# A change to a kernel

A Trainium2 kernel in Tile for eight cores. Each change is traced through the code before it is run; then its result is given, and at the end why.

## The inputs

From the reference program:

~~~python
D_MODEL = 1024
BATCH = 1
SEQ = 1024
DEPTH = 1
N_META = 16
GRID_W = 64
NA_WIN_ROWS = 8
NA_WIN_COLS = 16
NA_HEADS = 8
NA_HEAD_DIM = 64
NA_WIDTH = NA_HEADS * NA_HEAD_DIM
GLA_HEADS = 4
GLA_DK = 64
GLA_DV = 128
GLA_KW = GLA_HEADS * GLA_DK
GLA_VW = GLA_HEADS * GLA_DV
GLA_GATE_RANK = 16
GLA_GATE_TAU = 16.0
GLA_CHUNK = 64
MIX_WIDTH = NA_WIDTH + GLA_VW
IN_COLS = 3 * NA_WIDTH + 2 * GLA_KW + 2 * GLA_VW + 2 * GLA_GATE_RANK
D_FF = 2816
CONV_W = 3
RMS_EPS = 1e-6
kernel_name = 'hybrid_na_gla_convffn_encoder'
_drawn_inputs = setup_float32
def setup_float32(seed: int = 0) -> dict:
    key = jax.random.key(0)
    ks = jax.random.split(key, 20)
    f32 = jnp.float32
    def nrm(k, shape, scale):
        return jax.random.normal(k, shape, f32) * scale
    def gain(k, shape):
        return 1.0 + 0.1 * jax.random.normal(k, shape, f32)
    return {
        'x': nrm(ks[0], (BATCH, SEQ, D_MODEL), 1.0),
        'meta_tokens': nrm(ks[1], (N_META, D_MODEL), 1.0),
        'norm_mix_pre': gain(ks[2], (DEPTH, D_MODEL)),
        'w_in': nrm(ks[3], (DEPTH, D_MODEL, IN_COLS), D_MODEL ** -0.5),
        'na_rel_bias': nrm(ks[4], (DEPTH, NA_HEADS, 2 * NA_WIN_ROWS - 1, 2 * NA_WIN_COLS - 1), 0.5),
        'na_out_gain': gain(ks[5], (DEPTH, NA_WIDTH)),
        'gla_gate_up_fwd': nrm(ks[6], (DEPTH, GLA_GATE_RANK, GLA_KW), GLA_GATE_RANK ** -0.5),
        'gla_gate_bias_fwd': nrm(ks[7], (DEPTH, GLA_KW), 0.5),
        'gla_gate_up_bwd': nrm(ks[8], (DEPTH, GLA_GATE_RANK, GLA_KW), GLA_GATE_RANK ** -0.5),
        'gla_gate_bias_bwd': nrm(ks[9], (DEPTH, GLA_KW), 0.5),
        'gla_out_gain': gain(ks[10], (DEPTH, GLA_DV)),
        'w_o': nrm(ks[11], (DEPTH, MIX_WIDTH, D_MODEL), MIX_WIDTH ** -0.5),
        'norm_mix_post': gain(ks[12], (DEPTH, D_MODEL)),
        'norm_ffn_pre': gain(ks[13], (DEPTH, D_MODEL)),
        'w_ffn_in': nrm(ks[14], (DEPTH, D_MODEL, 2 * D_FF), D_MODEL ** -0.5),
        'ffn_conv_w': nrm(ks[15], (DEPTH, CONV_W, 2 * D_FF), CONV_W ** -0.5),
        'ffn_conv_b': nrm(ks[16], (DEPTH, 2 * D_FF), 0.02),
        'w_ffn_out': nrm(ks[17], (DEPTH, D_FF, D_MODEL), D_FF ** -0.5),
        'norm_ffn_post': gain(ks[18], (DEPTH, D_MODEL)),
    }
def setup_float32(seed=0):
    import zlib
    import numpy as np
    out = dict(_drawn_inputs(seed))
    spreads = {}
    factors = {'ffn_conv_b': 3.481}
    for name, (base, spread) in spreads.items():
        noise = np.random.default_rng([zlib.crc32(name.encode()), seed]).standard_normal(out[name].shape)
        drawn = base * np.exp(spread * noise) if base else spread * noise
        out[name] = __import__('jax').numpy.asarray(drawn.astype(out[name].dtype))
    for name, factor in factors.items():
        out[name] = (out[name] * factor).astype(out[name].dtype)
    return out
def setup_inputs():
    return {k: jnp.asarray(v).astype(jnp.bfloat16) for k, v in setup_float32(0).items()}
~~~

## The kernel

This version passes the check below. Parts that the changes do not touch are left out, as marked.

~~~python
import numpy as np
import ml_dtypes
from concourse import mybir
import concourse.bass as bass
from concourse.libnrt import ArmIdentity
from concourse.replica_groups import get_dma_mask_from_physical
BF = mybir.dt.bfloat16
F32 = mybir.dt.float32
U8 = mybir.dt.uint8
A = mybir.ActivationFunctionType
OP = mybir.AluOpType
AX = mybir.AxisListType
RANKS = ("core_a", "core_b", "hbm")
PAIRS = ("core_a", "core_b")
EPS = 1e-6
NEG = -1e30
LNEXP = "natural_log_exp_and_others"
ALL = [list(range(8))]
def input_shard_spec():
    return {
        "na_rel_bias": (None, RANKS, None, None),
        "gla_gate_up_fwd": (None, None, PAIRS),
        "gla_gate_bias_fwd": (None, PAIRS),
        "gla_gate_up_bwd": (None, None, PAIRS),
        "gla_gate_bias_bwd": (None, PAIRS),
    }
def _constants():
    c = np.zeros((128, 256), np.float32)
    c[:, 0:128] = np.eye(128)
    c[64:128, 128:192] = np.eye(64)
    c[64:128, 192:256] = np.eye(64)
    return c.astype(ml_dtypes.bfloat16)
def _halo_pick():
    h = np.zeros((16, 8, 2), np.float32)
    for r in range(8):
        h[r, r, 0] = 1.0
        h[8 + r, r, 1] = 1.0
    return h.reshape(16, 16).astype(ml_dtypes.bfloat16)
def _upper():
    m = np.zeros((128, 8, 64), np.uint8)
    for p in range(128):
        m[p, :, : p % 64] = 1
    return m.reshape(128, 512)
def kernel(tc, ins, outs):
    nc = tc.nc
    V, S, G, PE, SP = nc.vector, nc.scalar, nc.gpsimd, nc.tensor, nc.sync
    PS = bass.MemoryType.PSUM
    SYNC = mybir.DependencyInfo(mybir.DependencyClass.Sync, mybir.DependencyReason.DATA)
# ... lines 49 to 55 left out
    def apx(a, pattern):
        return bass.AP(a.tensor, a.offset, [list(a.ap[0])] + pattern)
    keep = tc.alloc_tile_pool(name="keep", bufs=1)
    psp = tc.alloc_tile_pool(name="psp", bufs=1, space=PS)
    xp = tc.alloc_tile_pool(name="xp", bufs=1, side="right")
    dram = tc.alloc_tile_pool(name="dr", bufs=1, space=bass.MemoryType.DRAM)
    att = tc.alloc_tile_pool(name="att", bufs=1)
    def big(shape=(128, 512), dt=F32, name="big"):
        return psp.tile(list(shape), dt, name=name, tag="big", bufs=3)
    def sps(name="S"):
        return psp.tile([128, 512], F32, name=name, tag="S", bufs=2)
    def trp(shape, dt=BF, name="trp"):
        return psp.tile(list(shape), dt, name=name, tag="tr", bufs=2)
    def sm(shape, dt=F32, name="sm"):
        return psp.tile(list(shape), dt, name=name, tag="sm", bufs=1)
    ET = mybir.EngineType
# ... lines 72 to 76 left out
    cst = keep.tile([128, 256], BF, name="cst")
    xt = [xp.tile([128, 1024], BF, name=f"xt{t}", tag="xt", bufs=6) for t in range(8)]
    mt = xp.tile([16, 1024], BF, name="mt")
    wA = xp.tile([128, 8, 512], BF, name="wA")
    stA = xp.tile([8, 128], BF, name="stA")
    stB = xp.tile([73, 128], BF, name="stB")
    stC = xp.tile([128, 128], BF, name="stC")
    S.dma_start(out=stA[:], in_=ins["norm_mix_pre"][0].rearrange("(a b) -> a b", b=128))
    S.dma_start(out=cst[:], in_=cst_d[:, :])
    S.dma_start(out=xt[0][:], in_=x[0:128, :])
    S.dma_start(out=mt[:], in_=meta[:, :])
    S.preload_act_table_set(LNEXP)
    ident = cst[:, 0:128]
    dup = cst[64:128, 128:256]
# ... lines 91 to 104 left out
    ones = keep.tile([128, 512], BF, name="ones")
    V.memset(ones[:], 1.0)
    eps = keep.tile([128, 1], F32, name="eps")
    V.memset(eps[:], EPS)
    one = keep.tile([128, 1], F32, name="one")
    V.memset(one[:], 1.0)
    rrow = att.tile([1, 512], BF, name="rrow", tag="rr", bufs=1)
    V.memset(rrow[:], 0.0)
    up = att.tile([33, 128], BF, name="up")
# ... lines 114 to 116 left out
    tp = att.tile([16, 482], BF, name="tp")
    ta = att.tile([16, 3, 23, 32], BF, name="ta")
    V.memset(ta[:], 0.0)
    cand = xp.tile([16, 1024], BF, name="cand")
    V.memset(cand[:], 0.0)
    uT = xp.tile([128, 8, 1040], BF, name="uT")
    fA = att.tile([128, 1088], BF, name="fA")
    fB = att.tile([128, 1088], BF, name="fB")
    fC = att.tile([128, 1088], BF, name="fC")
    fG = att.tile([128, 1088], BF, name="fG")
    qn = att.tile([64, 4, 16, 16], BF, name="qn")
    for f_ in (fA, fB, fC):
        V.memset(f_[:, 0:48], 0.0)
    zT = att.tile([33, 2 + 17 * 66], BF, name="zT")
# ... lines 131 to 135 left out
    sg = att.tile([128, 2], F32, name="sg")
# ... lines 137 to 140 left out
    Dm = att.tile([128, 64, 17], F32, name="Dm")
    V.memset(Dm[:, :, 0:1], 0.0)
    Tr = att.tile([128, 64, 17], F32, name="Tr")
    V.memset(Tr[:, :, 0:1], 0.0)
    Pt = [att.tile([128, 512], BF, name=f"P{i}") for i in range(3)]
    for i in range(3):
        V.memset(Pt[i][:, 400:512], 0.0)
    pay = att.tile([128, 8, 130], BF, name="pay")
    gpay = att.tile([128, 8, 130], BF, name="gpay")
    V.memset(pay[:, 7, 129:130], 0.0)
    V.memset(gpay[64:128, 7, 129:130], 0.0)
    At = att.tile([128, 9, 128], BF, name="At")
    V.memset(At[:], 0.0)
    rst = att.tile([128, 9, 66], BF, name="rst")
    V.memset(rst[:], 1.0)
    V.memset(rst[:, :, 0:1], 0.0)
    R = att.tile([128, 512], BF, name="R", tag="rr", bufs=1)
# ... lines 158 to 173 left out
    ball = att.tile([128, 2, 3, 12, 32], BF, name="ball")
    def sel(o, i, pat, base, cm):
        G.affine_select(o, i, pattern=pat, compare_op=OP.is_ge, fill=NEG, base=base, channel_multiplier=cm)
    def win(off):
        a_ = tp[:, off:off + 1]
        return bass.AP(a_.tensor, a_.offset, [list(a_.ap[0]), [31, 15], [1, 32]])
# ... lines 180 to 186 left out
    xo = xp.tile([128, 1024], BF, name="xo")
    pick = xp.tile([16, 2], BF, name="pick")
# ... lines 189 to 193 left out
    upm = att.tile([128, 512], U8, name="upm")
    G.dma_start(out=upm[:], in_=up_d[:, :])
    wo = keep.tile([128, 8, 1024], BF, name="wo")
    tav = ta[:]
    for rb in range(2):
        for ir in range(8):
            src = bass.AP(tav.tensor, tav.offset + 32 * (11 - 4 * rb - ir), [list(tav.ap[0]), [736, 3], [1, 384]])
            SP.dma_start(out=ball[16 * ir:16 * ir + 16, rb].rearrange("p t a b -> p t (a b)"), in_=src)
    for q in range(2):
        SP.dma_start(out=wo[0:64, 4 * q:4 * q + 4, :], in_=w_o[256 * q:256 * q + 256, :].rearrange("(s p) n -> p s n", p=64))
        SP.dma_start(out=wo[64:128, 4 * q:4 * q + 4, :], in_=w_o[512 + 256 * q:768 + 256 * q, :].rearrange("(s p) n -> p s n", p=64))
    gpost = keep.tile([128, 1024], BF, name="gpost")
    gp = ins["norm_ffn_post"][0]
    G.dma_start(out=gpost[:], in_=bass.AP(gp.tensor, gp.offset, [[0, 128], [1, 1024]]))
    NKEEP = 7
    wf = [keep.tile([128, 8, 2, 256], BF, name=f"wf{g}") if g < NKEEP else None for g in range(11)]
    def load_wf(g):
        for hf in range(2):
            SP.dma_start(out=wf[g][:, :, hf, :], in_=w_fi[:, :, 2816 * hf + 256 * g:2816 * hf + 256 * g + 256])
    load_wf(0)
    def row_masks(rb):
        lo, hi = (79, -80) if rb == 0 else (15, -16)
        b_ = ball[:, rb]
        sel(b_[:, :, 0:4, :], b_[:, :, 0:4, :], [[0, 3], [16, 4], [0, 32]], lo, -1)
        sel(b_[:, :, 8:12, :], b_[:, :, 8:12, :], [[0, 3], [-16, 4], [0, 32]], hi, 1)
    for g in range(1, 4):
        load_wf(g)
    def load_wf_half(g, hf):
        return SP.dma_start(out=wf[g][:, :, hf, :], in_=w_fi[:, :, 2816 * hf + 256 * g:2816 * hf + 256 * g + 256])
    vec = keep.tile([128, 73], F32, name="vec")
    vecC = keep.tile([128, 128], F32, name="vecC")
    gpre = keep.tile([128, 8], BF, name="gpre")
    gpre8 = keep.tile([128, 8], BF, name="gpre8")
    g_mix, g_fpre, g_wo = 0, 8, 16
    def col(i):
        return vec[:, i:i + 1]
    gbias = vec[:, 72:73]
    def tap(i, b):
        r = 44 * i + b
        return vecC[:, r:r + 1] if r < 128 else vec[:, 68 + r - 128:69 + r - 128]
    rs = {}
    def warm(n, nm="w"):
        ps = big(name="warm" + nm)
        for i in range(n):
            PE.matmul(ps[:], lhsT=ones[:, 0:128], rhs=ones[:], start=(i == 0), stop=(i == n - 1))
    ss = xp.tile([128, 9], F32, name="ss")
    V.memset(ss[:, 0:1], 0.0)
    def squares(tile_, p, c):
        junk = xp.tile([128, 1024], BF, name="junk", tag="junk", bufs=1)
        S.activation(junk[0:p, :], tile_[0:p, :], A.Square, accum_out=ss[0:p, c:c + 1])
    def rstds(a, b):
        S.activation(ss[:, a:b], ss[:, a:b], A.Ln, bias=eps[:, 0:1], scale=1.0 / 1024)
        S.activation(ss[:, a:b], ss[:, a:b], A.Exp, scale=-0.5)
    def scaled(tile_, p, c):
        xs = xp.tile([128, 1024], BF, name="xs", tag="xs", bufs=2)
        V.tensor_scalar(xs[0:p, :], tile_[0:p, :], ss[0:p, c:c + 1], None, OP.mult)
        return xs
    def flip(src, p):
        ps = trp([128, 8, 128], BF, "xtp")
        for kk in range(8):
            PE.transpose(ps[:, kk, 0:p], src[0:p, 128 * kk:128 * kk + 128], ident[0:p, 0:p])
        return ps
    def flipped(ps, p, c0):
        V.tensor_copy(uT[:, :, c0:c0 + p], ps[:, :, 0:p])
    def scale_w(c0, w, g_=None):
        V.tensor_tensor(wA[:, :, c0:c0 + w], wA[:, :, c0:c0 + w], apx((g_ or gpre)[:], [[1, 8], [0, w]]), OP.mult)
    def rstd_diag():
        d = []
        for t in range(4):
            dg = xp.tile([128, 128], BF, name="dg", tag="dg", bufs=4)
            V.tensor_scalar(dg[:], ident, ss[:, t + 1:t + 2], None, OP.mult)
            d.append(dg)
        return d
    def rstd_cols(d):
        ps = big(name="Rp")
        for t in range(4):
            PE.matmul(ps[:, 128 * t:128 * t + 128], lhsT=ones[:, 0:128], rhs=d[t][:], start=True, stop=True)
        S.activation(R[:], ps[:], A.Copy)
    def proj(h, b, mid=None):
        c0, d0 = 16 + 512 * h, 64 + 512 * h
        ps = big(name=f"pj{b}")
        for k in range(8):
            if k == 4 and mid:
                mid()
            PE.matmul(ps[:], lhsT=wA[:, k, 128 * b:128 * b + 128], rhs=uT[:, k, c0:c0 + 512], start=(k == 0), stop=(k == 7))
        return ps
    def proj_out(h, b, ps):
        d0 = 64 + 512 * h
        d = slice(d0, d0 + 512)
        if b == 0:
            zo = zv[0:32, 1 + 8 * h:9 + 8 * h, 1:65]
            if h == 0:
                V.tensor_tensor(fG[:, d], ps[:], R[:], OP.mult)
                G.tensor_copy(zo, fG[0:32, d].rearrange("p (n j) -> p n j", j=64))
            else:
                S.activation(zo, ps[0:32, :].rearrange("p (n j) -> p n j", j=64), A.Copy)
                S.activation(fG[64:128, d], ps[64:128, :], A.Copy)
            G.tensor_scalar(fG[64:128, d], fG[64:128, d], -80.0, None, OP.max)
        elif b == 1:
            if h == 0:
                V.tensor_tensor(fA[:, d], ps[:], R[:], OP.mult)
            else:
                S.activation(fA[:, d], ps[:], A.Copy)
            G.tensor_copy(qn[:, :, 8 * h:8 * h + 8, :].rearrange("p b r c -> p r b c"), fA[0:64, d].rearrange("p (r b c) -> p r b c", b=4, c=16))
        else:
            f_ = fB if b == 2 else fC
            if h == 0:
                V.tensor_tensor(f_[:, d], ps[:], R[:], OP.mult)
            elif b == 2:
                V.tensor_copy(f_[:, d], ps[:])
            else:
                S.activation(f_[:, d], ps[:], A.Copy)
    def proj_meta():
        ps = sm([128, 4, 16], name="pjm")
        for b in range(4):
            for k in range(8):
                PE.matmul(ps[:, b, :], lhsT=wA[:, k, 128 * b:128 * b + 128], rhs=uT[:, k, 0:16], start=(k == 0), stop=(k == 7))
        d = slice(48, 64)
        S.activation(zv[0:32, 0, 49:65], ps[0:32, 0, :], A.Copy)
        S.activation(fA[:, d], ps[:, 1, :], A.Copy)
        S.activation(fB[:, d], ps[:, 2, :], A.Copy)
        S.activation(fC[:, d], ps[:, 3, :], A.Copy)
        S.activation(fG[64:128, d], ps[64:128, 0, :], A.Copy)
        G.tensor_scalar(fG[64:128, d], fG[64:128, d], -80.0, None, OP.max)
    eT = att.tile([128, 17], F32, name="eT")
    q1 = att.tile([128, 17, 64], BF, name="q1")
    k1 = att.tile([128, 17, 64], BF, name="k1")
    k1f = k1[:].rearrange("p n j -> p (n j)")
    vt = att.tile([128, 9, 64], BF, name="vt")
    kt = att.tile([128, 9, 128], BF, name="kt")
    def pr(n):
        return (8, 64) if n == 0 else ((n - 1) // 2, 64 * ((n - 1) % 2))
    gt = {}
    HN = ((0, 9), (9, 17))
    def gp_(name, dt=F32):
        return att.tile([128, 9 * 66], dt, name=name, tag="gp" if dt == F32 else "gpb" + name, bufs=3 if dt == F32 else 1)
    def gates_mm(h):
        n0, n1 = HN[h]
        mn, sp = gp_("mn"), gp_("sp")
        gt[h] = [mn, sp, 66 * (n1 - n0)]
        pre = []
        for a, b in ((n0, n0 + 5 - h), (n0 + 5 - h, n1)):
            a0, a1 = 66 * a, 66 * b
            o = slice(a0 - 66 * n0, a1 - 66 * n0)
            ps = sps("pre")
            PE.matmul(ps[0:64, 0:a1 - a0], lhsT=up[:, 0:64], rhs=zT[:, 1 + a0:1 + a1], start=True, stop=True)
            PE.matmul(ps[64:128, 0:a1 - a0], lhsT=up[:, 64:128], rhs=zT[:, a0:a1], start=True, stop=True)
            pre.append((ps[:, 0:a1 - a0], o))
        gt[h].append(pre)
    def gates_abs(h):
        mn, sp, w, pre = gt[h]
        (pa, oa), (pb, ob) = pre
        S.activation(sp[:, oa], pa, A.Abs, bias=gbias)
        V.tensor_scalar(mn[:, ob], pb, gbias, 0.0, OP.add, OP.min)
        S.activation(sp[:, ob], pb, A.Abs, bias=gbias)
        V.tensor_scalar(mn[:, oa], pa, gbias, 0.0, OP.add, OP.min)
        S.activation(sp[:, 0:w], sp[:, 0:w], A.Exp, scale=-1.0)
        S.activation(sp[:, 0:w], sp[:, 0:w], A.Ln, bias=one[:, 0:1])
    def gates_scan(h):
        mn, sp, w, pre = gt[h]
        (V if h == 0 else G).tensor_tensor(mn[:, 0:w], mn[:, 0:w], sp[:, 0:w], OP.subtract)
        X = gp_("X")
        V.tensor_tensor_scan(X[:, 0:w], rst[:].rearrange("p n j -> p (n j)")[:, 0:w], mn[:, 0:w], 0.0, OP.mult, OP.add)
        gt[h] = X[:, 0:w].rearrange("p (n j) -> p n j", j=66)
    def gates_exp_k(h):
        n0, n1 = HN[h]
        S.activation(k1[:, n0:n1, :], gt[h][:, :, 1:65], A.Exp, scale=sg[:, 1:2])
    def gates_exp_q(h):
        n0, n1 = HN[h]
        S.activation(eT[:, n0:n1], gt[h][:, :, 65], A.Exp, scale=1.0 / 16)
        S.activation(q1[:, n0:n1, :], gt[h][:, :, 1:65], A.Exp, scale=sg[:, 0:1])
    def dup_qk(h):
        work = []
        p0 = sm([128, 2, 64], name="dup0") if h == 0 else None
        a, b = ((1, 9), (9, 17))[h]
        for i, (dst, src) in enumerate(((k1, fB), (q1, fA))):
            if h == 0:
                PE.matmul(p0[:, i, :], lhsT=dup, rhs=src[64:128, 0:64], start=True, stop=True)
                work.append((dst[:, 0, :], p0[:, i, :]))
            ps = trp([128, 512], F32, "dupp") if h == 0 else big(name="dupp")
            PE.matmul(ps[:], lhsT=dup, rhs=src[64:128, 64 * a:64 * b], start=True, stop=True)
            work.append((dst[:, a:b, :], ps[:].rearrange("p (n j) -> p n j", j=64)))
        yield
        for i, (d_, p_) in enumerate(work):
            if 2 * i == len(work):
                yield
            V.tensor_tensor(d_, p_, d_, OP.mult)
    def bigb(shape, name):
        return psp.tile(list(shape), BF, name=name, tag="big", bufs=3)
    def token_major_v(h):
        ps = bigb([128, 5, 64], "vtp")
        for s in range(4):
            c = 64 + 128 * (4 * h + s)
            PE.transpose(ps[:, s, :], fC[64:128, c:c + 128], ident[64:128, 64:128])
        if h == 0:
            PE.transpose(ps[64:128, 4, :], fC[64:128, 0:64], ident[64:128, 64:128])
        yield
        if h == 0:
            V.tensor_copy(vt[64:128, 8, :], ps[64:128, 4, :])
        V.tensor_copy(vt[:, 4 * h:4 * h + 4, :], ps[:, 0:4, :])
    def token_major_k(h):
        ps = bigb([128, 5, 128], "ktp")
        for s in range(4):
            c = 64 + 128 * (4 * h + s)
            PE.transpose(ps[:, s, :], k1f[:, c:c + 128], ident)
        if h == 0:
            PE.transpose(ps[0:64, 4, :], k1f[:, 0:64], ident)
        yield
        if h == 0:
            V.tensor_copy(kt[64:128, 8, :], ps[0:64, 4, :])
        V.tensor_copy(kt[:, 4 * h:4 * h + 4, :], ps[:, 0:4, :])
    def scores(h):
        pf, pb = big((128, 4, 64), name="Af"), big((128, 4, 64), name="Ab")
        for n in range(1 + 8 * h, 9 + 8 * h):
            s, p0 = pr(n)
            PE.matmul(pf[p0:p0 + 64, s - 4 * h, :], lhsT=k1[0:64, n, :], rhs=q1[0:64, n, :], start=True, stop=True)
            PE.matmul(pb[p0:p0 + 64, s - 4 * h, :], lhsT=k1[64:128, n, :], rhs=q1[64:128, n, :], start=True, stop=True)
        if h == 0:
            p2 = big((128, 2, 64), name="Af0")
            PE.matmul(p2[64:128, 0, :], lhsT=k1[0:64, 0, :], rhs=q1[0:64, 0, :], start=True, stop=True)
            PE.matmul(p2[0:64, 1, :], lhsT=k1[64:128, 0, :], rhs=q1[64:128, 0, :], start=True, stop=True)
        yield
        for p0 in (0, 64):
            o = At[p0:p0 + 64, 4 * h:4 * h + 4, p0:p0 + 64]
            S.activation(o, pf[p0:p0 + 64], A.Copy)
            V.copy_predicated(o, upm[p0:p0 + 64, 0:256].rearrange("p (n j) -> p n j", j=64), pb[p0:p0 + 64])
        if h == 0:
            S.activation(At[64:128, 8, 64:128], p2[64:128, 0, :], A.Copy)
            V.copy_predicated(At[64:128, 8, 64:128], upm[64:128, 0:64], p2[0:64, 1, :])
    sil = {}
    def silu_exp(h):
        a, b = ((48, 576), (576, 1088))[h]
        t2 = att.tile([128, 528], F32, name="t2", tag="t2", bufs=1)
        us = t2[64:128, 0:b - a]
        sil[h] = t2
        S.activation(us, fG[64:128, a:b], A.Exp, scale=-1.0)
        yield
        S.activation(us, us, A.Ln, bias=one[64:128, 0:1])
        yield
        S.activation(us, us, A.Exp, scale=-1.0)
        silu_mul(h)
    def silu_mul(h):
        a, b = ((48, 576), (576, 1088))[h]
        t2 = sil[h]
        us = t2[64:128, 0:b - a]
        o = 16 if h == 0 else 0
        G.tensor_tensor(gpay[64:128, 4 * h:4 * h + 4, 1:129], fG[64:128, 64 + 512 * h:576 + 512 * h].rearrange("p (d c) -> p d c", c=128),
                        t2[64:128, o:o + 512].rearrange("p (d c) -> p d c", c=128), OP.mult)
        if h == 0:
            G.tensor_tensor(gpay[64:128, 0, 0:1], fG[64:128, 63:64], t2[64:128, 15:16], OP.mult)
    def halos(p_, lo):
        G.tensor_copy(p_[lo:128, 1:8, 0:1], p_[lo:128, 0:7, 128:129])
        G.tensor_copy(p_[lo:128, 0:7, 129:130], p_[lo:128, 1:8, 1:2])
    SS = att.tile([128, 64, 17], BF, name="SS")
    Sr = att.tile([128, 17, 64], BF, name="Sr")
    def chunk_states():
        pd = []
        for par in range(2):
            ps = big((128, 8, 64), name="Dp")
            for i in range(8):
                m = 2 * i + 2 - par
                s, p0 = pr(m - 1)
                PE.matmul(ps[0:64, i, :], lhsT=kt[p0:p0 + 64, s, 0:64], rhs=vt[p0:p0 + 64, s, :], start=True, stop=True)
                s, p0 = pr(17 - m)
                PE.matmul(ps[64:128, i, :], lhsT=kt[p0:p0 + 64, s, 64:128], rhs=vt[p0:p0 + 64, s, :], start=True, stop=True)
            pd.append(ps)
        yield
        for par in range(2):
            o = Dm[:, :, 2 - par:17 - par:2]
            i_ = pd[par][:].rearrange("p m d -> p d m")
            if par:
                V.tensor_copy(o, i_)
            else:
                S.activation(o, i_, A.Copy)
    def chunk_decay():
        G.tensor_copy(Tr[0:64, :, 1:17], apx(eT[0:64, 0:16], [[0, 64], [1, 16]]))
        G.tensor_copy(Tr[64:128, :, 1:17], apx(eT[64:128, 15:16], [[0, 64], [-1, 16]]))
    def chunk_scan(hf):
        yield
        c = slice(32 * hf, 32 * hf + 32)
        V.tensor_tensor_scan(SS[:, c].rearrange("p d m -> p (d m)"), Dm[:, c].rearrange("p d m -> p (d m)"), Tr[:, c].rearrange("p d m -> p (d m)"), 0.0, OP.add, OP.mult)
        yield
        yield
        S.activation(Sr[0:64, :, c].rearrange("p m d -> p d m"), SS[0:64, c], A.Copy)
        V.tensor_copy(Sr[64:128, :, c].rearrange("p m d -> p d m"), apx(SS[64:128, 32 * hf:32 * hf + 1, 16:17], [[17, 32], [-1, 17]]))
    def gla_out(hb):
            ps = big((64, 4, 128), name="op")
            for i in range(4):
                s = 4 * hb + i
                PE.matmul(ps[:, i, :], lhsT=vt[:, s, :], rhs=At[:, s, :], start=True, stop=False)
                PE.matmul(ps[:, i, 0:64], lhsT=Sr[:, 2 * s + 1, :], rhs=q1[:, 2 * s + 1, :], start=False, stop=False)
                PE.matmul(ps[:, i, 64:128], lhsT=Sr[:, 2 * s + 2, :], rhs=q1[:, 2 * s + 2, :], start=False, stop=True)
            yield
            S.activation(pay[64:128, 4 * hb:4 * hb + 4, 1:129], ps[:], A.Copy)
    def gla_meta():
        ps = big((64, 64), name="op0")
        PE.matmul(ps[:], lhsT=Sr[:, 0, :], rhs=q1[:, 0, :], start=True, stop=False)
        PE.matmul(ps[:], lhsT=vt[64:128, 8, :], rhs=At[64:128, 8, 64:128], start=False, stop=True)
        yield
        V.tensor_copy(pay[64:128, 0, 0:1], ps[:, 63:64])
    Bk = fB[0:64, 64:1088].rearrange("p (r c) -> p r c", c=64)
    Cv = fC[0:64, 64:1088].rearrange("p (r c) -> p r c", c=64)
    KC = (0, 8, 24, 32)
    vn = att.tile([128, 16, 64], BF, name="vn")
    vm = att.tile([16, 64], BF, name="vm")
    tiles = [(rb, cb) for rb in range(2) for cb in range(4)]
    Sps, Dg, Tps, TS = {}, {}, {}, {}
    marks = []
    def na_values():
        ps = trp([128, 16, 64], BF, "vnp")
        for ci in range(4):
            vw = att.tile([64, 512], BF, name="vw", tag="vw", bufs=4)
            (G if ci % 2 else V).tensor_copy(vw[:].rearrange("p (r c) -> p r c", c=32), Cv[:, :, KC[ci]:KC[ci] + 32])
            for rg in range(4):
                PE.transpose(ps[:, 4 * ci + rg, :], vw[:, 128 * rg:128 * rg + 128], ident[0:64, 0:64])
        yield
        S.activation(vn[:], ps[:], A.Copy)
    def na_meta_values():
        ps = trp([16, 64], BF, "vmp")
        PE.transpose(ps[:], fC[0:64, 48:64], ident[0:64, 0:64])
        S.activation(vm[:], ps[:], A.Copy)
    def na_scores(t):
        rb, cb = tiles[t]
        kr0, kc0 = 4 * rb, KC[cb]
        ps = sps()
        ql = qn[:, cb, 8 * rb:8 * rb + 8, :].rearrange("p r c -> p (r c)")
        PE.matmul(ps[:, 0:384], lhsT=ql, rhs=Bk[:, kr0:kr0 + 12, kc0:kc0 + 32], start=True, stop=False)
        PE.matmul(ps[:, 0:384], lhsT=ident, rhs=ball[:, rb, (0, 1, 1, 2)[cb]].rearrange("p a b -> p (a b)"), start=False, stop=True)
        PE.matmul(ps[:, 384:400], lhsT=ql, rhs=fB[0:64, 48:64], start=True, stop=True)
        Sps[t] = ps
    def na_max(t):
        mx = att.tile([128, 1], F32, name="mx", tag="mx", bufs=3)
        V.tensor_reduce(mx[:], Sps[t][:, 0:400], axis=AX.X, op=OP.max, negate=True)
        Tps[t] = mx
    def na_exp(t):
        sm_ = att.tile([128, 1], F32, name="sum", tag="sum", bufs=3)
        S.activation(Pt[t % 3][:, 0:400], Sps[t][:, 0:400], A.Exp, bias=Tps[t][:, 0:1], accum_out=sm_[:])
        Dg[t] = sm_
    def na_diag(t):
        sm_ = Dg[t]
        marks.append(V.reciprocal(sm_[:], sm_[:]))
        dg = att.tile([128, 128], BF, name="pdg", tag="pdg", bufs=3)
        V.tensor_scalar(dg[:], ident, sm_[:, 0:1], None, OP.mult)
        Dg[t] = dg
    def na_flip(t):
        pt = trp([128, 4, 128], F32, "pt")
        for j in range(4):
            PE.matmul(pt[:, j, :], lhsT=Pt[t % 3][:, 128 * j:128 * j + 128], rhs=Dg[t][:], start=True, stop=True)
        TS[t] = att.tile([128, 4, 128], BF, name="PT", tag="PT", bufs=2)
        return pt
    def na_flip_copy(t, pt):
        S.activation(TS[t][:], pt[:], A.Copy)
    def na_out(t):
        rb, cb = tiles[t]
        po = sm([64, 128], name="po") if t < 6 else psp.tile([64, 128], F32, name="po", tag="S", bufs=2)
        for j in range(3):
            PE.matmul(po[:], lhsT=vn[:, 4 * cb + rb + j, :], rhs=TS[t][:, j, :], start=(j == 0), stop=False)
        PE.matmul(po[:], lhsT=vm[:], rhs=TS[t][0:16, 3, :], start=False, stop=True)
        return po
    def na_put(t, po):
        rb, cb = tiles[t]
        V.tensor_copy(pay[0:64, 4 * rb:4 * rb + 4, 1:129].rearrange("p d (e c) -> p d e c", e=2)[:, :, :, 16 * cb:16 * cb + 16],
                      po[:].rearrange("p (d e c) -> p d e c", d=4, e=2))
    def na_meta():
        ps = big([1, 16], name="Sm")
        PE.matmul(ps[:], lhsT=fA[0:64, 63:64], rhs=fB[0:64, 48:64], start=True, stop=True)
        yield
        mx = att.tile([1, 1], F32, name="mxm")
        V.tensor_reduce(mx[:], ps[:], axis=AX.X, op=OP.max, negate=True)
        sm_ = att.tile([1, 1], F32, name="summ")
        pm = att.tile([1, 16], BF, name="pm")
        S.activation(pm[:], ps[:], A.Exp, bias=mx[:, 0:1], accum_out=sm_[:])
        yield
        V.reciprocal(sm_[:], sm_[:])
        V.tensor_scalar(pm[:], pm[:], sm_[:, 0:1], None, OP.mult)
        yield
        pt = bigb([16, 2], "ptm")
        PE.transpose(pt[:, 0:1], pm[:], ident[0:1, 0:1])
        yield
        PTm = att.tile([16, 1], BF, name="PTm")
        V.tensor_copy(PTm[:], pt[:, 0:1])
        yield
        po = big([64, 1], name="pom")
        PE.matmul(po[:], lhsT=vm[:], rhs=PTm[:], start=True, stop=True)
        yield
        V.tensor_copy(pay[0:64, 0, 0:1], po[:])
    hT = keep.tile([128, 8, 130], BF, name="hT")
    def own_rows():
        yield
        ps = psp.tile([128, 8, 128], BF, name="xop", tag="S", bufs=2)
        for k in range(8):
            PE.transpose(ps[:, k, :], xo[:, 128 * k:128 * k + 128], ident)
        yield
        S.activation(hT[:, :, 1:129], ps[:], A.Copy)
        ps = psp.tile([128, 128], BF, name="vpc", tag="S", bufs=2)
        PE.transpose(ps[:], stC[:], ident)
        S.activation(vecC[:], ps[:], A.Copy)
    def own_halo():
        ps = sm([128, 8, 2], name="halo")
        for k in range(8):
            PE.matmul(ps[:, k, :], lhsT=cand[:, 128 * k:128 * k + 128], rhs=pick[:], start=True, stop=True)
        S.activation(hT[:, :, 0:130:129], ps[:], A.Copy)
    def run(p):
        for _ in p:
            pass
    warm(10)
    ps = sm([128, 8], BF, "vpa")
    PE.transpose(ps[:], stA[:], ident[0:8, 0:8])
    V.tensor_copy(gpre[:], ps[:])
    V.tensor_scalar(gpre8[:], gpre[:], 0.125, None, OP.mult)
    for t in range(4):
        squares(xt[t], 128, t + 1)
        if t == 0:
            squares(mt, 16, 0)
        ps = flip(xt[t], 128)
# ... lines 609 to 618 left out
    ps = flip(xs, 16)
# ... lines 620 to 623 left out
    rstds(5, 7)
    proj_out(0, 0, pj)
    pj = proj(0, 1)
    scale_w(384, 128)
# ... lines 628 to 632 left out
    xs5 = scaled(xt[5], 128, 6)
    ps = flip(xs, 128)
    ps5 = flip(xs5, 128)
    proj_out(0, 1, pj)
    proj_meta()
    proj_out(0, 2, pj2)
    flipped(ps, 128, 528)
    xs6 = scaled(xt[6], 128, 7)
    ps6 = flip(xs6, 128)
    xs7 = scaled(xt[7], 128, 8)
    flipped(ps5, 128, 656)
    psv = psp.tile([128, 73], BF, name="vpb", tag="S", bufs=2)
    PE.transpose(psv[:], stB[:], ident[0:73, 0:73])
    flipped(ps6, 128, 784)
    hold = []
    pj3 = proj(0, 3, lambda: hold.append(flip(xs7, 128)))
    V.tensor_copy(vec[:], psv[:])
    flipped(hold[0], 128, 912)
    run(silu_exp(0))
    gates_mm(0)
    pj = proj(1, 0)
    proj_out(0, 3, pj3)
    gates_abs(0)
    gates_scan(0)
    row_masks(0)
    row_masks(1)
    proj_out(1, 0, pj)
    pj2 = proj(1, 2)
    gates_mm(1)
    proj_out(1, 2, pj2)
    gates_abs(1)
    pj3 = proj(1, 3)
    gates_exp_k(0)
    na_scores(0)
    na_scores(1)
    proj_out(1, 3, pj3)
    dp0 = dup_qk(0)
    next(dp0)
    na_max(0)
    na_exp(0)
    pj1 = proj(1, 1)
    gates_scan(1)
    na_max(1)
    na_exp(1)
    next(dp0)
    na_meta_values()
    def step(t, *pieces):
        if 1 <= t <= 8:
            pt = na_flip(t - 1)
        if t < 6:
            na_scores(t + 2)
        if t >= 2:
            po = na_out(t - 2)
        if t < 8:
            na_diag(t)
        if t < 6:
            na_max(t + 2)
        if 1 <= t < 7:
            na_exp(t + 1)
        if 1 <= t <= 8:
            na_flip_copy(t - 1, pt)
        if t >= 2:
            na_put(t - 2, po)
        for p in pieces:
            next(p, None)
    s1 = silu_exp(1)
    mq = na_meta()
    k0, k1_, v0, v1 = token_major_k(0), token_major_k(1), token_major_v(0), token_major_v(1)
    cst_ = chunk_states()
    sc0, sc1, a0, a1 = chunk_scan(0), chunk_scan(1), scores(0), scores(1)
    g0, g1, gm = gla_out(0), gla_out(1), gla_meta()
    ow = own_rows()
    next(sc0), next(sc1), next(ow)
    nv = na_values()
    def act(f, *a):
        f(*a)
        yield
    step(0, nv, act(gates_exp_k, 1), act(proj_out, 1, 1, pj1), nv, act(gates_exp_q, 0), dp0, mq)
    dp1 = dup_qk(1)
    step(1, dp1, dp1, k0, v0, act(gates_exp_q, 1), k0, v0, mq)
    chunk_decay()
    for i in (0, 1):
        G.tensor_scalar(wo[:, i, :], wo[:, i, :], col(g_wo + i), None, OP.mult)
    step(2, k1_, v1, dp1, k1_, v1, cst_, cst_, mq)
    step(3, sc0, s1, a0)
    step(4, sc0, sc0, a0, sc1, mq)
    step(5, sc1, sc1, s1, mq, a1)
    step(6, a1, mq, g0, s1)
    halos(gpay, 64)
    own_halo()
    step(7, mq, g0, g1, gm, ow)
    step(8, g1, gm, ow)
    step(9)
    V.tensor_copy(pay[:, 1:8, 0:1], pay[:, 0:7, 128:129])
    last = V.tensor_copy(pay[:, 0:7, 129:130], pay[:, 1:8, 1:2])
    warm(6)
    def behind(d, i):
        tc.add_manual_dep(d.ins, i.ins.name, SYNC, reason="weights paced by the attention")
    for g, hf, t in ((4, 0, 0), (4, 1, 1), (5, 0, 2), (5, 1, 4)):
        behind(load_wf_half(g, hf), marks[t])
    xp.release()
    wp = tc.alloc_tile_pool(name="wp", bufs=1, side="right", reuse_waits="tile")
    w2 = wp.tile([128, 22, 1024], BF, name="w2")
    for s in (2, 3, 4):
        S.activation(wo[:, s, :], wo[:, s, :], A.Copy, scale=col(g_wo + s))
    for s in (5, 6, 7):
        V.tensor_scalar(wo[:, s, :], wo[:, s, :], col(g_wo + s), None, OP.mult)
    grx = keep.tile([128, 8, 130], BF, name="grx")
    mix = keep.tile([128, 8, 130], BF, name="mix")
    with tc.collective(replica_groups=ALL, shared_outs=[grx[64:128], mix[:]], sems=2) as cc:
        r0, r1_ = cc.sems
        n = cc.remote_dma_broadcast_einops(grx[64:128], gpay[64:128], remote_sem=r0, rearrange="R p S f -> S p R f")
        n2 = cc.remote_dma_broadcast_einops(mix[:], pay[:], remote_sem=r1_, rearrange="R p S f -> S p R f")
        cc.wait_inc(r0, n, acquire=[grx[64:128]])
        cc.wait_inc(r1_, n2, acquire=[mix[:]])
    att.release()
    fp = tc.alloc_tile_pool(name="fp", bufs=1, reuse_waits="tile")
    wq = tc.alloc_tile_pool(name="wq", bufs=1, side="right", reuse_waits="tile")
    sq = fp.tile([128, 8, 130], BF, name="sq")
    arrived = V.tensor_tensor(sq[:, 0:4], mix[:, 0:4], mix[:, 0:4], OP.mult)
    V.tensor_tensor(sq[:, 4:8], mix[:, 4:8], mix[:, 4:8], OP.mult)
    for hf in range(2):
        behind(load_wf_half(6, hf), arrived)
    for j in range(11):
        SP.dma_start(out=w2[:, 2 * j:2 * j + 2, :], in_=w_fo[:, 2 * j:2 * j + 2, :])
    for g in range(NKEEP, 11):
        wf[g] = wq.tile([128, 8, 2, 256], BF, name=f"wf{g}")
        load_wf(g)
    V.tensor_tensor(mix[64:128], mix[64:128], grx[64:128], OP.mult)
    rn = fp.tile([128, 4, 130], BF, name="rn")
    lt = fp.tile([128, 130], F32, name="lt")
    lt2 = fp.tile([128, 390], F32, name="lt2")
    nsc = fp.tile([128, 1], F32, name="nsc")
    V.memset(nsc[0:64], 1.0 / 512)
    V.memset(nsc[64:128], 1.0 / 128)
    psn = sm([128, 130], name="psn")
    psg = big((128, 3, 130), name="psg")
    for h in range(4):
        for e in range(2):
            PE.matmul(psn[64:128, :] if h == 0 else psg[64:128, h - 1, :], lhsT=ones[64:128, 0:64], rhs=sq[64:128, 2 * h + e, :], start=(e == 0), stop=(e == 1))
        if h == 1:
            for s in range(8):
                PE.matmul(psn[0:64, :], lhsT=ones[0:64, 0:64], rhs=sq[0:64, s, :], start=(s == 0), stop=(s == 7))
    warm(9, "1")
    S.activation(lt[:, 0:130], psn[:], A.Ln, bias=eps[:, 0:1], scale=nsc[:, 0:1])
    S.activation(lt2[64:128], psg[64:128].rearrange("p a b -> p (a b)"), A.Ln, bias=eps[64:128, 0:1], scale=1.0 / 128)
    S.activation(rn[:, 0, :], lt[:, 0:130], A.Exp, scale=-0.5)
    S.activation(rn[64:128, 1:4, :], lt2[64:128].rearrange("p (a b) -> p a b", b=130), A.Exp, scale=-0.5)
    V.tensor_tensor(mix[:, 0:2], mix[:, 0:2], apx(rn[:, 0, :], [[0, 2], [1, 130]]), OP.mult)
    V.tensor_tensor(mix[0:64, 2:8], mix[0:64, 2:8], apx(rn[0:64, 0, :], [[0, 6], [1, 130]]), OP.mult)
    m_ = mix[64:128, 2:8, :].rearrange("p (h e) f -> p h e f", e=2)
    V.tensor_tensor(m_, m_, apx(rn[64:128, 1, :], [[130, 3], [0, 2], [1, 130]]), OP.mult)
    sq2 = fp.tile([128, 8, 130], BF, name="sq2")
    sq3 = fp.tile([128, 8, 130], BF, name="sq3")
    cr = fp.tile([128, 8, 130], BF, name="cr")
    mg = fp.tile([128, 8, 130], BF, name="mg")
    mgg = fp.tile([128, 8, 130], BF, name="mgg")
    sqh = fp.tile([128, 8, 130], BF, name="sqh")
    hg = fp.tile([128, 8, 130], BF, name="hg")
    G.tensor_tensor(sqh[:], hT[:], hT[:], OP.mult)
    G.tensor_tensor(hg[:], hT[:], apx(vec[:, g_fpre:g_fpre + 1], [[1, 8], [0, 130]]), OP.mult)
    pss, psa, psb = sm([128, 130], name="pss"), sps("psa"), sps("psb")
    def row_sums(t, which=(0, 1, 2)):
        for w in which:
            p_, q_ = ((pss, sq2), (psa[:, 0:130], sq3), (psb[:, 0:130], cr))[w]
            for k in range(3 * t, min(8, 3 * t + 3)):
                PE.matmul(p_[:], lhsT=ones[:, 0:128], rhs=q_[:, k, :], start=(k == 0), stop=(k == 7))
    hs = fp.tile([128, 130], F32, name="hs")
    lr = fp.tile([128, 130], F32, name="lr")
    r1 = fp.tile([128, 130], BF, name="r1")
    for t in range(3):
        nb = 3 if t < 2 else 2
        c = slice(3 * t, 3 * t + nb)
        ps = big((128, 3, 130), name=f"mo{t}")
        for i in range(nb):
            m = 3 * t + i
# ... lines 809 to 812 left out
        if t == 1:
            hsum = big((128, 130), name="hsum")
            for k in range(8):
                PE.matmul(hsum[:], lhsT=ones[:, 0:128], rhs=sqh[:, k, :], start=(k == 0), stop=(k == 7))
        if t == 2:
            S.activation(sq2[:, c, :], ps[:, 0:nb, :], A.Square)
            row_sums(2, (0,))
            S.activation(lr[:], pss[:], A.Ln, bias=eps[:, 0:1], scale=1.0 / 1024)
            S.activation(r1[:], lr[:], A.Exp, scale=-0.5)
        V.tensor_tensor(mg[:, c, :], ps[:, 0:nb, :], apx(vec[:, g_mix + 3 * t:g_mix + 3 * t + 1], [[1, nb], [0, 130]]), OP.mult)
        if t < 2:
            S.activation(sq2[:, c, :], ps[:, 0:nb, :], A.Square)
            S.activation(sq3[:, c, :], mg[:, c, :], A.Square)
        else:
            V.tensor_tensor(sq3[:, c, :], mg[:, c, :], mg[:, c, :], OP.mult)
        if t == 1:
# ... lines 829 to 833 left out
    r2 = fp.tile([128, 130], BF, name="r2")
    tt = fp.tile([128, 130], F32, name="tt")
    bc4 = [[0, 4], [1, 130]]
    u = fp.tile([128, 8, 130], BF, name="u")
    h2 = fp.tile([128, 8, 130], BF, name="h2")
# ... lines 839 to 846 left out
    V.tensor_tensor(mgg[:, cb_], mgg[:, cb_], hg[:, cb_], OP.add)
    S.activation(lr[:], tt[:], A.Ln, bias=eps[:, 0:1], scale=1.0 / 1024)
    S.activation(r2[:], lr[:], A.Exp, scale=-0.5)
    for c in (ca, cb_):
        V.tensor_tensor(u[:, c], mgg[:, c], apx(r2[:], bc4), OP.mult)
    G.tensor_tensor(h2[:], mg[:], apx(r1[:], [[0, 8], [1, 130]]), OP.mult)
    G.tensor_tensor(h2[:], h2[:], hT[:], OP.add)
    psp.release()
    order.__exit__(None, None, None)
    pf_ = tc.alloc_tile_pool(name="pf", bufs=1, space=PS, reuse_waits="tile")
    y = [pf_.tile([128, 512], F32, name=f"y{i}") for i in range(2)]
    gT = fp.tile([128, 22, 128], BF, name="gT")
    LAG = 5
    def ffn_out(j, halves=(0, 1)):
        for hf in halves:
            PE.matmul(y[hf][:], lhsT=gT[:, j, :], rhs=w2[:, j, 512 * hf:512 * hf + 512], start=(j == 0), stop=(j == 21))
    NOS = mybir.DependencyInfo(mybir.DependencyClass.NoSync, mybir.DependencyReason.SCHED_ONLY)
    h2t = fp.tile([128, 1024], BF, name="h2t")
    def residual():
        ps = pf_.tile([128, 8, 128], BF, name="h2p")
        for k in range(8):
            tr_ = PE.transpose(ps[:, k, :], h2[:, k, 1:129], ident)
            tc.add_manual_dep(tr_.ins, mm.ins.name, NOS, reason="residual inside the ffn")
        V.tensor_copy(h2t[:], ps[:].rearrange("p a b -> p (a b)"))
    for j in range(22):
# ... lines 872 to 875 left out
        for hf in range(2):
            b = 22 * hf + j
            ps = pf_.tile([128, 130], F32, name="ff", tag="ff", bufs=5)
            for k in range(8):
                mm = PE.matmul(ps[:], lhsT=wf[g][:, k, hf, 128 * i:128 * i + 128], rhs=u[:, k, :], start=(k == 0), stop=(k == 7))
            c = fp.tile([128, 128], F32, name="cv", tag="cv", bufs=8)
            S.activation(c[:], ps[:, 1:129], A.Identity, bias=vec[:, 24 + b:25 + b], scale=tap(1, b))
            V.scalar_tensor_tensor(c[:], ps[:, 0:128], tap(0, b), c[:], OP.mult, OP.add)
            V.scalar_tensor_tensor(c[:], ps[:, 2:130], tap(2, b), c[:], OP.mult, OP.add)
            cs.append(c)
        lastg = S.activation(cs[1][:], cs[1][:], A.Gelu_apprx_tanh)
        (V if j == 21 else G).tensor_tensor(gT[:, j, :], cs[0][:], cs[1][:], OP.mult)
        if j >= LAG:
            ffn_out(j - LAG)
# ... lines 890 to 894 left out
    tc.add_manual_dep(pre.ins, lastg.ins.name, NOS, reason="table after the last gelu")
    fs = fp.tile([128, 2], F32, name="fs")
    jk = fp.tile([128, 512], BF, name="jk", tag="jk", bufs=2)
    sq0 = S.activation(jk[:], y[0][:], A.Square, accum_out=fs[:, 0:1])
    tc.add_manual_dep(sq0.ins, pre.ins.name, NOS, reason="table before the last norm")
    mine = fp.tile([128, 1024], BF, name="mine")
    yg = fp.tile([128, 1024], BF, name="yg")
    V.tensor_scalar(fs[:, 0:1], fs[:, 0:1], 1.0 / 1024, EPS, OP.mult, OP.add)
    jk = fp.tile([128, 512], BF, name="jk2", tag="jk", bufs=2)
    S.activation(jk[:], y[1][:], A.Square, accum_out=fs[:, 1:2])
    V.tensor_tensor(yg[:, 0:512], y[0][:], gpost[:, 0:512], OP.mult)
    V.tensor_tensor(yg[:, 512:1024], y[1][:], gpost[:, 512:1024], OP.mult)
    S.activation(fs[:, 1:2], fs[:, 1:2], A.Ln, bias=fs[:, 0:1], scale=1.0 / 1024)
    rl = fp.tile([128, 1], F32, name="rl")
    S.activation(rl[:], fs[:, 1:2], A.Exp, scale=-0.5)
    S.activation(yg[:, 512:1024], yg[:, 512:1024], A.Copy, scale=rl[:, 0:1])
    V.scalar_tensor_tensor(mine[:, 0:512], yg[:, 0:512], rl[:, 0:1], h2t[:, 0:512], OP.mult, OP.add)
# ... lines 912 to 917 left out
    GROUPS = tuple((r,) for r in range(1, 8))
# ... lines 919 to 925 left out
                def mk(r):
                    return get_dma_mask_from_physical(chip[r].pa.phys, t.phys)
# ... lines 928 to 945 left out
~~~

## The check

Each version is built for the chip and then run in the instruction-level simulator with its race detector on. The run must end, and the outputs must be finite and agree with the reference within bounds. A version can fail by a data race, a semaphore race, a deadlock, NaN or inf, wrong values, a read of memory that it has not written, or a refusal by the build. The simulator fills memory that was never written with NaN and refuses most reads of bytes that still belong to an earlier tile. Tile gives a tile its slot at its first write; tiles of one tag take their slots in the order in which the code first writes them, while other ready work may be reordered; a deadlock over slots is found when the kernel is built. The race detector takes semaphore waits and drains, with what follows from them, as order. Queue order serves between TensorE's matmuls and transposes, except in the row-tile case below; on another engine it does not order a compute instruction's write after an earlier compute instruction's read, whatever the distance. It also counts as data races, when nothing orders them, two engines on one PSUM bank and 32-partition quadrant, reads included; two matmuls from different row tiles of one tiling mode into one bank and quadrant; and two Pool instructions in which different Q7 cores both read or both write the same 16 partitions, the cores being counted from each operand's start partition. A wait on an engine's compute instruction covers its earlier compute instructions. Most reads of SBUF or PSUM bytes last written under another tensor's name are refused, padding included.

## Change 1, to the kernel above

~~~diff
--- before.py
+++ after.py
@@ -358,39 +358,36 @@
     def gates_exp_k(h):
         n0, n1 = HN[h]
         S.activation(k1[:, n0:n1, :], gt[h][:, :, 1:65], A.Exp, scale=sg[:, 1:2])
+    def gates_exp_t(h):
+        n0, n1 = HN[h]
+        S.activation(eT[:, n0:n1], gt[h][:, :, 65], A.Exp, scale=1.0 / 16)
     def gates_exp_q(h):
         n0, n1 = HN[h]
-        S.activation(eT[:, n0:n1], gt[h][:, :, 65], A.Exp, scale=1.0 / 16)
         S.activation(q1[:, n0:n1, :], gt[h][:, :, 1:65], A.Exp, scale=sg[:, 0:1])
-    def dup_qk(h):
+    def dup_one(h, dst, src, early=False):
         work = []
-        p0 = sm([128, 2, 64], name="dup0") if h == 0 else None
         a, b = ((1, 9), (9, 17))[h]
-        for i, (dst, src) in enumerate(((k1, fB), (q1, fA))):
-            if h == 0:
-                PE.matmul(p0[:, i, :], lhsT=dup, rhs=src[64:128, 0:64], start=True, stop=True)
-                work.append((dst[:, 0, :], p0[:, i, :]))
-            ps = trp([128, 512], F32, "dupp") if h == 0 else big(name="dupp")
-            PE.matmul(ps[:], lhsT=dup, rhs=src[64:128, 64 * a:64 * b], start=True, stop=True)
-            work.append((dst[:, a:b, :], ps[:].rearrange("p (n j) -> p n j", j=64)))
-        yield
-        for i, (d_, p_) in enumerate(work):
-            if 2 * i == len(work):
-                yield
+        if h == 0:
+            p0 = sm([128, 64], name="dup0")
+            PE.matmul(p0[:], lhsT=dup, rhs=src[64:128, 0:64], start=True, stop=True)
+            work.append((dst[:, 0, :], p0[:]))
+        ps = trp([128, 512], F32, "dupp") if early else big(name="dupp")
+        PE.matmul(ps[:], lhsT=dup, rhs=src[64:128, 64 * a:64 * b], start=True, stop=True)
+        work.append((dst[:, a:b, :], ps[:].rearrange("p (n j) -> p n j", j=64)))
+        yield
+        for d_, p_ in work:
             V.tensor_tensor(d_, p_, d_, OP.mult)
     def bigb(shape, name):
         return psp.tile(list(shape), BF, name=name, tag="big", bufs=3)
-    def token_major_v(h):
-        ps = bigb([128, 5, 64], "vtp")
-        for s in range(4):
-            c = 64 + 128 * (4 * h + s)
+    def token_major_v():
+        ps = bigb([128, 9, 64], "vtp")
+        for s in range(8):
+            c = 64 + 128 * s
             PE.transpose(ps[:, s, :], fC[64:128, c:c + 128], ident[64:128, 64:128])
-        if h == 0:
-            PE.transpose(ps[64:128, 4, :], fC[64:128, 0:64], ident[64:128, 64:128])
-        yield
-        if h == 0:
-            V.tensor_copy(vt[64:128, 8, :], ps[64:128, 4, :])
-        V.tensor_copy(vt[:, 4 * h:4 * h + 4, :], ps[:, 0:4, :])
+        PE.transpose(ps[64:128, 8, :], fC[64:128, 0:64], ident[64:128, 64:128])
+        yield
+        V.tensor_copy(vt[:, 0:8, :], ps[:, 0:8, :])
+        V.tensor_copy(vt[64:128, 8, :], ps[64:128, 8, :])
     def token_major_k(h):
         ps = bigb([128, 5, 128], "ktp")
         for s in range(4):
@@ -666,15 +663,21 @@
     na_scores(0)
     na_scores(1)
     proj_out(1, 3, pj3)
-    dp0 = dup_qk(0)
-    next(dp0)
+    dk0, dk1, dq0, dq1 = dup_one(0, k1, fB, True), dup_one(1, k1, fB), dup_one(0, q1, fA), dup_one(1, q1, fA)
+    next(dk0)
     na_max(0)
     na_exp(0)
     pj1 = proj(1, 1)
+    nv, va = na_values(), token_major_v()
+    next(nv)
     gates_scan(1)
     na_max(1)
+    gates_exp_k(1)
+    gates_exp_t(0)
+    gates_exp_t(1)
+    next(dk0, None)
     na_exp(1)
-    next(dp0)
+    chunk_decay()
     na_meta_values()
     def step(t, *pieces):
         if 1 <= t <= 8:
@@ -697,31 +700,28 @@
             next(p, None)
     s1 = silu_exp(1)
     mq = na_meta()
-    k0, k1_, v0, v1 = token_major_k(0), token_major_k(1), token_major_v(0), token_major_v(1)
+    k0, k1_ = token_major_k(0), token_major_k(1)
     cst_ = chunk_states()
     sc0, sc1, a0, a1 = chunk_scan(0), chunk_scan(1), scores(0), scores(1)
     g0, g1, gm = gla_out(0), gla_out(1), gla_meta()
     ow = own_rows()
     next(sc0), next(sc1), next(ow)
-    nv = na_values()
     def act(f, *a):
         f(*a)
         yield
-    step(0, nv, act(gates_exp_k, 1), act(proj_out, 1, 1, pj1), nv, act(gates_exp_q, 0), dp0, mq)
-    dp1 = dup_qk(1)
-    step(1, dp1, dp1, k0, v0, act(gates_exp_q, 1), k0, v0, mq)
-    chunk_decay()
+    step(0, dk1, act(proj_out, 1, 1, pj1), va, nv, va, dk1, k0, k0)
     for i in (0, 1):
         G.tensor_scalar(wo[:, i, :], wo[:, i, :], col(g_wo + i), None, OP.mult)
-    step(2, k1_, v1, dp1, k1_, v1, cst_, cst_, mq)
-    step(3, sc0, s1, a0)
-    step(4, sc0, sc0, a0, sc1, mq)
-    step(5, sc1, sc1, s1, mq, a1)
-    step(6, a1, mq, g0, s1)
+    step(1, k1_, k1_, cst_, act(gates_exp_q, 0), dq0, cst_, mq)
+    step(2, sc0, dq0, act(gates_exp_q, 1), dq1, a0, dq1, mq)
+    step(3, sc0, sc0, sc1, a0, mq)
+    step(4, sc1, sc1, mq, a1, s1)
+    step(5, mq, a1, g0, s1, mq)
+    step(6, g0, mq, g1, gm, s1, ow)
     halos(gpay, 64)
     own_halo()
-    step(7, mq, g0, g1, gm, ow)
-    step(8, g1, gm, ow)
+    step(7, g1, gm, ow)
+    step(8)
     step(9)
     V.tensor_copy(pay[:, 1:8, 0:1], pay[:, 0:7, 128:129])
     last = V.tensor_copy(pay[:, 0:7, 129:130], pay[:, 1:8, 1:2])
~~~

### Trace

1. Hunks in order.
 a. `gates_exp_t` is split from `gates_exp_q`: eT written from column 65 of X, and q1 written separately.
 b. `dup_one` replaces `dup_qk`: one `sm` tile `dup0` [128,64] per h=0 call, plus one `dupp` in tag `tr` (early) or `big`.
 c. `token_major_v` becomes one call: `vtp` [128,9,64] BF in `big`.
 d. The prologue now starts dk0, nv, gates_exp_k(1), both gates_exp_t and chunk_decay.
 e. Steps 0 to 8 get new piece lists.
 Among the tags touched are `big` (3), `S` (2), `tr` (2), `sm` (1) and `gp` (3).

2. Does eT reach `chunk_decay` complete? `gates_exp_t(0)` writes eT[:,0:9] and `gates_exp_t(1)` writes eT[:,9:17], both coded before `chunk_decay()`. That call reads columns 0..15 forward and 15..0 backward from `eT[64:128, 15:16]` with step -1. Every byte has a writer under its own name. The Pool operands start at partition 0 against 0 and 64 against 64, so within each of the two copies a core reads and writes the same 16 partitions.

3. The `gp` slots: sp0, mn0 and X0 fill three. sp1 and mn1 take the places of sp0 and mn0. X1 is written by the scan after `mn - sp`, and sp1 has no reader after that subtraction, so its slot frees while X0 still waits for `gates_exp_q(0)` in step 1. No cycle arises.

4. `dup_one` arithmetic: for h=0, k1[:,0,:] is multiplied by p0 and k1[:,1:9,:] by ps, whose 512 columns are 8×64. For h=1, columns 576..1088 of fB feed k1[:,9:17]. `gates_exp_k(0)` and `gates_exp_k(1)` precede dk0's and dk1's second halves, and `gates_exp_q(0/1)` precede those of dq0 and dq1. fA's second half comes from `proj_out(1,1)` in step 0, while dq1 reads it in step 2. VectorE takes one PSUM input and one SBUF input, so the operands are legal.

5. `token_major_v`: 9·64·2 = 1152 bytes, inside one 2 KiB bank. s=0 reads fC columns 64..191, s=4 columns 576..703, s=7 columns 960..1087; slot 8 writes only partitions 64..127, and the copy of slot 8 reads only those. All nine transposes read partitions 64..127, hence one row tile. fC's second half was written by `proj_out(1,3)` before va starts.

6. `tr` slots: dk0's `dupp` takes one and `vnp` (2048 bytes) the other. `vmp` needs a third placement, and `next(dk0, None)` has already coded the products that free `dupp`. `vnp` frees in step 0 through `S.activation(vn[:], ps[:], A.Copy)`, and pt(0) comes in step 1. `vw` has four tiles for four buffers.

7. `big` through steps 0 to 2. Step 0: pj1, dupp(k1), vtp, ktp0; `proj_out(1,1)` frees pj1 before ktp0. Step 1: ktp1, Dp, Dp, dupp(q0), Sm; ktp1 is evacuated by the second `k1_`, and the second `cst_` frees both Dp tiles before Sm.
 Step 2: Sm is held, dupp(q1) takes one slot and Af the third. Ab needs a slot, and Af0 another. dupp(q1)'s reader is the second dq1, coded after a0, and Sm's readers are the last mq of that step. Neither reader needs Ab or Af0. TensorE waits, VectorE and ScalarE free the slots, and the matmuls continue.

8. `sm` has one slot. dq0 writes `dup0` in step 1; its reader is the second `dq0` in step 2's pieces. Before those pieces, step 2 executes `po = na_out(t - 2)`, which is po(0), `sm` since 0 < 6, and codes `na_put(0, po)` on VectorE. Is there a cycle? po(0) waits for dup0's release, which waits for `V.tensor_tensor(d_, p_, d_, OP.mult)`. That multiplication needs only the dup matmul and `gates_exp_q(0)`, both coded in step 1. It does not need po.
 The one edge that could close a cycle is VectorE keeping code order, with `na_put(0)` ahead of the multiplication. Tile gives slots at first write and orders first writes within the tag, while other ready work may be moved ahead. `na_put(0)` is not ready and the multiplication is, so the multiplication can go first. Data dependencies alone form no cycle.
 However, `order.__exit__(None, None, None)` later closes a context whose opening lies in omitted lines. If that context pins VectorE to code order, this place is a build-time deadlock. The omitted lines cannot be read here, so this stays a risk.

9. `big` from step 3 on. Step 3's second a0 frees Af, Ab and Af0. Step 4: ptm, Af, Ab make three. Step 5: mq copies PTm and frees ptm, a1 evacuates, g0 opens op, the second mq opens pom. Step 6: g0 copies, mq copies pom, g1 and gm open. Step 7 copies both. No reader hides behind a blocked writer.

10. Generator counts. mq needs seven calls: steps 1, 2, 3, 4, 5, 5, 6 give seven, so pay[0:64,0,0:1] is written. s1 needs three: steps 4, 5, 6, before `halos(gpay, 64)`. sc0, after its initial `next`, is called in steps 2, 3, 3, and sc1 in steps 3, 4, 4; both reach the Sr copies. a0 runs in steps 2 and 3, a1 in 4 and 5, g0 in 5 and 6, g1 and gm in 6 and 7, each twice. cst_ runs twice in step 1. ow runs in steps 6 and 7 after its initial call. Nothing is left unfinished.

11. Consumers. The scan in step 2 needs Dm (second `cst_`, step 1) and Tr (chunk_decay). `scores(0)` in step 2 reads q1 chunks 0..8 after dq0's second half; `scores(1)` in step 4 reads q1 chunks 9..16 after dq1. `gla_out(0)` in step 5 reads Sr chunks 1..8, finished in step 4. na_scores(4) in step 2 needs qn rows 8..15, written from `proj_out(1,1)` in step 0. vn is copied in step 0 and vm earlier, both before na_out(0).

12. `S` slots: `xop` in step 6 follows na_exp(6), coded in step 5; `vpc` in step 7 follows na_exp(7). po(6) and po(7) in steps 8 and 9 follow their evacuations. `own_halo` sits in `sm` between po(4) and po(5), each evacuated in its own step. hT columns 0 and 129 come from own_halo and 1..128 from ow, which do not overlap.

13. Weighing. Values, counts, shapes and initialised bytes all close. The riskiest access is po(0) in the single `sm` slot while dup0 is held; the line that closes it is dq0's multiplication, which is ready without po and may be moved ahead of `na_put(0)`. The forecast is a pass, with a build-time slot deadlock there as the main alternative.

Verdict before the run: it passes the check (chance of passing: 57 in 100).

### Result

The version deadlocked.

~~~text
concourse.bass_interp.DeadlockException: Deadlock detected!
Tile po_810 (needed by I-811, InstMatmult from kernel.py::547) is waiting for a slot of tag 'sm' of pool 'psp' (bufs=1); all of that tag's slots are held by dup0_792.
If the tiles on a line above must be live at the same time, raise bufs= for their tag or give some of them another tag.
Core 0, ins I-812, InstMatmult from kernel.py::547 deadlocked waiting for instruction I-811, InstMatmult from kernel.py::547 to start in instruction I-812
Core 0, ins I-813, InstMatmult from kernel.py::547 deadlocked waiting for instruction I-812, InstMatmult from kernel.py::547 to start in instruction I-813
Core 0, ins I-814, InstMatmult from kernel.py::548 deadlocked waiting for instruction I-813, InstMatmult from kernel.py::547 to start in instruction I-814
Core 0, ins I-823, InstTensorCopy from kernel.py::552 deadlocked waiting for instruction I-814, InstMatmult from kernel.py::548 to complete in instruction I-823
Core 0, ins I-824, InstTensorScalarPtr from kernel.py::471 deadlocked waiting for instruction I-823, InstTensorCopy from kernel.py::552 to start in instruction I-824
Core 0, ins I-825, InstTensorTensor from kernel.py::379 deadlocked waiting for instruction I-824, InstTensorScalarPtr from kernel.py::471 to start in instruction I-825
Core 0, ins I-826, InstTensorTensor from kernel.py::379 deadlocked waiting for instruction I-825, InstTensorTensor from kernel.py::379 to start in instruction I-826
Core 0, ins I-829, InstMatmult from kernel.py::375 deadlocked waiting for instruction I-814, InstMatmult from kernel.py::548 to start in instruction I-829
Core 0, ins I-832, InstMatmult from kernel.py::406 deadlocked waiting for instruction I-826, InstTensorTensor from kernel.py::379 to complete in instruction I-832
Core 0, ins I-832, InstMatmult from kernel.py::406 deadlocked waiting for instruction I-829, InstMatmult fr
~~~

## Trying a fix

Step 8 named this cycle as a risk: po_810 lacks the `sm` slot of dup0_792, whose product is I-825 or I-826, held in order behind the scan I-824 and `na_put` I-823. The product must precede `na_put(0)`, so dq0's second call belongs in step 1.

~~~diff
--- before.py
+++ after.py
@@ -713,6 +713,6 @@
     for i in (0, 1):
         G.tensor_scalar(wo[:, i, :], wo[:, i, :], col(g_wo + i), None, OP.mult)
-    step(1, k1_, k1_, cst_, act(gates_exp_q, 0), dq0, cst_, mq)
-    step(2, sc0, dq0, act(gates_exp_q, 1), dq1, a0, dq1, mq)
+    step(1, k1_, k1_, cst_, act(gates_exp_q, 0), dq0, cst_, dq0, mq)
+    step(2, sc0, act(gates_exp_q, 1), dq1, a0, dq1, mq)
     step(3, sc0, sc0, sc1, a0, mq)
     step(4, sc1, sc1, mq, a1, s1)
~~~

Both products of dq0 now stand before `na_put(0)` on VectorE and need only step 1 matmuls and `gates_exp_q(0)`, so `sm` frees before po(0). The main risk is `big` in step 2: Sm, dupp and Af hold three slots while Ab waits, yet the second dq1 and mq need none of a0's matmuls. Later `S`, `sm` and `big` tiles also close in order, so a pass is likely unless a left-out line interferes. Chance of passing: 82 in 100.

The patched version passed the check.

The run confirms that moving both dq0 products into step 1 breaks the circle; the patched version was not run on a chip. The patch cures the fault. A second slot for `sm` has no room: `big`, `S`, `tr` and `sm` hold 3, 2, 2 and 1 slots, each at least one bank, and PSUM has eight banks. Given up is the place of these products behind sc0's scan in step 2. The printed steps show no other place to mend.

## Why change 1 failed

With one slot in a tag and each engine keeping code order, the last reader of the tile in it has to stand, in its engine's order, ahead of everything that waits for the next tile. That VectorE keeps code order here comes from the message, in its waits for the previous instruction to start. Before the change dup0 held the columns for both k1 and q1, and its last product was coded in step 0, two steps ahead of po(0).

On a chip. The build stops while the instructions are being ordered, so no program exists and nothing reaches a chip.

The trace in hindsight. Step 8 found the exact place and then closed it wrongly: "`na_put(0)` is not ready and the multiplication is, so the multiplication can go first." That took a permission to reorder other work as a guarantee. Its fallback, that a context might pin the order, was the truth in effect; the message shows the pinning, though not which line causes it. That the `order` context was open over these steps is likely, since its opening is not printed.

Step 7 leans on the same kind of reasoning but needs no overtaking: Ab and Af0 wait on readers on VectorE and ScalarE that are coded after the a0 matmuls, and neither these readers nor anything ahead of them in their engines' order depends on those tiles. The patched version keeps that arrangement and passed. Step 13 ranked po(0) first as a risk, yet forecast a pass.

To carry over. When a change splits a generator over two pipeline steps, check, for each tag whose slots are all held, whether a held tile's last reader now stands behind work that waits for the tag's next tile, the fixed part of the next step included. With an ordering context that may be open, assume each engine keeps code order when testing for a cycle.
